# A change to a kernel

A Trainium2 kernel in raw Bass. Each change is traced through the code before it is run; then its result is given, and at the end why.

## The inputs

From the reference program:

~~~python
D_MODEL = 1024
BATCH = 1
SEQ = 256
DEPTH = 1
PLE_DIM = 256
EPS = 1e-6
ROPE_THETA = 10000.0
MOBA_HEADS = 8
MOBA_HEAD_DIM = 64
MOBA_BLOCK = 256
MOBA_TOPK = 3
MOBA_Q_CHUNK = 16
MOBA_WIDTH = MOBA_HEADS * MOBA_HEAD_DIM
MLA_HEADS = 8
MLA_Q_LORA = 256
MLA_KV_LORA = 128
MLA_NOPE_DIM = 64
MLA_ROPE_DIM = 32
MLA_V_DIM = 64
MLA_QK_DIM = MLA_NOPE_DIM + MLA_ROPE_DIM
MLA_WIDTH = MLA_HEADS * MLA_V_DIM
MLA_Q_BLOCK = 128
N_EXPERTS = 32
TOP_K = 4
D_EXPERT = 1024
SWIGLU_LIMIT = 7.0
SWIGLU_ALPHA = 1.702
EXPERT_ROW_BLOCK = 128
IN_SPLITS = (MOBA_WIDTH, MOBA_WIDTH, MOBA_WIDTH, MLA_Q_LORA, MLA_KV_LORA, MLA_ROPE_DIM, D_MODEL, D_MODEL)
D_IN = 3 * MOBA_WIDTH + MLA_Q_LORA + MLA_KV_LORA + MLA_ROPE_DIM + 2 * D_MODEL
CHUNK = 64
N_MEM = 256
MEM_HEADS = 4
MEM_HEAD_DIM = D_MODEL // MEM_HEADS
MIX_WIDTH = D_MODEL
HG_WIDTH = MIX_WIDTH // 2
HG_HEADS = 4
HG_HEAD_DIM = HG_WIDTH // HG_HEADS
SB_WIDTH = MIX_WIDTH - HG_WIDTH
SB_HEADS = 8
SB_BLOCK = 128
D_FF = 2816
def setup_inputs(seed=0):
    out = dict(first_inputs(seed))
    for name, value in second_inputs(seed + 1).items():
        if name != "x":
            out[name + "_2"] = value
    return out
def setup_inputs(seed=0):
    import zlib
    import numpy as np
    out = dict(_drawn_inputs(seed))
    spreads = {}
    factors = {'moba_q_norm': 3.197,
     'moba_k_norm': 4.007,
     'mla_q_lat_norm': 8.0,
     'mla_kv_lat_norm': 4.194,
     'mla_q_norm': 3.175,
     'mla_k_norm': 4.929,
     'b_gate_up': 8.0,
     'b_down': 8.0,
     'g_ple': 8.0,
     'ffn1_norm_2': 7.203,
     'mix_norm_2': 3.469,
     'hg_gnorm_2': 8.0,
     'sb_gnorm_2': 29.698,
     'mem_q_norm_2': 8.0,
     'mem_kv_norm_2': 8.0,
     'ffn2_norm_2': 22.838}
    for name, (base, spread) in spreads.items():
        noise = np.random.default_rng([zlib.crc32(name.encode()), seed]).standard_normal(out[name].shape)
        drawn = base * np.exp(spread * noise) if base else spread * noise
        out[name] = __import__('jax').numpy.asarray(drawn.astype(out[name].dtype))
    for name, factor in factors.items():
        out[name] = (out[name] * factor).astype(out[name].dtype)
    return out
~~~

## The kernel

This version passes the check below. Parts that the changes do not touch are left out, as marked.

~~~python
from contextlib import ExitStack
from typing import NamedTuple
import numpy as np
# ... lines 4 to 9 stand in the diff
AXX = mybir.AxisListType.X
S, D, EPS = 256, 1024, 1e-6
NE, DE, CAP = 32, 1024, 64
DFF = 2816
STAGE = 99
C_ID, C_CM, C_LT, C_GT, C_ONE, C_IOTA, C_RC, C_RS, C_MC, C_MS, C_HM = (
    0, 128, 256, 384, 512, 640, 704, 768, 832, 864, 896)
C_N = 896 + 8 * 128
def constants():
    c = np.zeros((128, C_N), np.float32)
    p, j = np.arange(128)[:, None], np.arange(128)[None, :]
    c[:, C_ID:C_ID + 128] = p == j
# ... lines 22 to 26 left out
    for half, cc, cs in ((32, C_RC, C_RS), (16, C_MC, C_MS)):
        inv = np.float32(10000.0) ** (-(np.arange(half, dtype=np.float32) / np.float32(half)))
        ang = np.arange(S, dtype=np.float32)[:, None] * inv.astype(np.float32)[None, :]
        for tt in range(2):
# ... lines 31 to 39 left out
COLV = [("g_mix", 8), ("g_ffn", 8), ("g_ple", 8), ("ffn1_norm_2", 8), ("mix_norm_2", 8), ("mem_q_norm_2", 8),
        ("mem_kv_norm_2", 8), ("ffn2_norm_2", 8), ("mla_q_lat_norm", 2), ("mla_kv_lat_norm", 1), ("hg_lb_raw_2", 8)]
ROWV = [("moba_q_norm", 64), ("moba_k_norm", 64), ("mla_q_norm", 96), ("mla_k_norm", 96), ("b_router", 32),
        ("hg_gnorm_2", 512), ("sb_gnorm_2", 512), ("final_norm_2", 1024)]
def offsets(table):
    at, out = 0, {}
# ... lines 46 to 49 left out
COL, COL_N = offsets(COLV)
ROW, ROW_N = offsets(ROWV)
# ... lines 52 to 57 left out
class Queue:
    def __init__(self, sem):
        self.sem, self.items, self.n, self.seen = sem, [], 0, {}
    def wait(self, *toks):
        for t in toks:
            if t is None:
                continue
            if not isinstance(t, Tok):
                self.wait(*t)
                continue
            s, v = t
            if self.seen.get(id(s), 0) < v:
                self.seen[id(s)] = v
                self.items.append(("wait", s, v))
    def __call__(self, fn, *toks, inc=True):
        self.wait(*toks)
# ... lines 74 to 77 left out
    def dma(self, out, in_, sem, count, *toks):
        self.wait(*toks)
        self.items.append(("dma", out, in_, sem))
        return Tok(sem, count)
    def raw(self, fn):
        self.items.append(("raw", fn))
    @property
    def last(self):
        return Tok(self.sem, self.n)
    def emit(self, eng):
        for it in self.items:
            if it[0] == "wait":
                eng.wait_ge(it[1], it[2])
            elif it[0] == "dma":
                eng.dma_start(it[1], it[2]).then_inc(it[3], 16)
            elif it[0] == "raw":
                it[1](eng)
            else:
# ... lines 96 to 125 stand in the diff
            return v.rearrange(f"p ({names}) -> p {names}", **dict(zip("abcd", shape)))
        st_at = [0]
        def stats(n):
            o = st_at[0]
            st_at[0] += n
            assert st_at[0] <= 640
            return stat[:, o:o + n]
# ... lines 133 to 135 left out
        def bc(ap, shape, *axes):
            for a in axes:
                ap = ap.unsqueeze(a)
            return ap.to_broadcast(shape)
        slot_sem = [sem(f"s_ring{i}") for i in range(NS)]
        slot_n = [0] * NS
        slot_free = [None] * NS
# ... lines 143 to 161 stand in the diff
        def mm(o, l, r, start, stop, *toks, inc=False):
            return T(lambda e: e.matmul(o, l, r, start=start, stop=stop, skip_group_check=True), *toks, inc=inc)
        def tr(o, i, n, *toks, inc=False):
            return T(lambda e: e.transpose(o, i, ident[0:n, 0:n]), *toks, inc=inc)
        def tt(q, o, a, b, op, *toks):
            return q(lambda e: e.tensor_tensor(o, a, b, op), *toks)
        def ts(q, o, a, s1, s2, op0, op1, *toks):
            if op1 is None:
                return q(lambda e: e.tensor_scalar(o, a, s1, None, op0), *toks)
            return q(lambda e: e.tensor_scalar(o, a, s1, s2, op0, op1), *toks)
        def stt(o, a, s, b, op0, op1, *toks):
            return V(lambda e: e.scalar_tensor_tensor(out=o, in0=a, scalar=s, in1=b, op0=op0, op1=op1), *toks)
        def tt_stt(q, o, a, s, b, *toks):
            return stt(o, a, s, b, ALU.mult, ALU.add, *toks)
        def act(o, i, f, *toks, **kw):
            return A(lambda e: e.activation(o, i, f, **kw), *toks)
# ... lines 178 to 181 left out
        def copy(q, o, i, *toks):
            if q is A:
                return A(lambda e: e.copy(o, i), *toks)
            return q(lambda e: e.tensor_copy(o, i), *toks)
        def rsqrt(ss, n, width, *toks):
            t = ts(V, ss, ss, 1.0 / n, EPS, ALU.mult, ALU.add, *toks)
            t = act(ss, ss, ACT.Sqrt, t)
            return recip(ss, t)
        class Rot:
            def __init__(self, banks):
                self.b, self.i = list(banks), 0
            def next(self):
                b = self.b[self.i % len(self.b)]
                self.i += 1
# ... lines 196 to 201 stand in the diff
                    for h in range(2):
                        o = PS[:, b, c * 256 + h * 128:c * 256 + h * 128 + 128]
# ... lines 204 to 209 stand in the diff
                else:
                    g = bc(colv[:, gcol + c0:gcol + c0 + m], [128, m, 256], 2)
                    t = tt(V, o, pv, g, ALU.mult, t, toks)
                bank_free[b] = [t]
                out_t.append(t)
            return out_t
        def norm_scale(src, dst, *toks):
            ss = stats(2)
            ts_ = [act(dst[:, h, :], src[:, h, :], ACT.Square, toks, accum_out=ss[:, h:h + 1]) for h in range(2)]
            t = rsqrt(ss, D, 2, ts_)
# ... lines 220 to 251 stand in the diff
                done.append(t2)
            return done
        s_x, s_c, s_misc = sem("s_x"), sem("s_c"), [sem(f"s_m{i}") for i in range(12)]
        misc_at = [0]
        def misc(o, i, *toks):
            s = s_misc[misc_at[0]]
            misc_at[0] += 1
            return G.dma(o, i, s, 16, *toks)
# ... lines 260 to 262 left out
        rowv_in = misc(rowv[:, :], d["rowv"][0:1, :].partition_broadcast(128) if False else d["rowv"].to_broadcast([128, ROW_N]))
        def R(name, n):
            return rowv[:, ROW[name]:ROW[name] + n]
        consts = [cst_in, colv_in, rowv_in]
        def finish(tok):
            s_out = sem("s_out")
            SP.dma(out.rearrange("(h p) n -> p h n", p=128), x[:, :, :], s_out, 16, tok)
            SP.wait(Tok(s_out, 16))
# ... lines 271 to 276 stand in the diff
        cc = W(3072, 2, 416)
# ... lines 278 to 286 stand in the diff
                       lambda h, n0, n, ps, t: copy(A, va[:, h, n0:n0 + n], ps, t))
        t_c = gemm_tok(xT, 8, w_in, 1536, 416, all8,
                       lambda h, n0, n, ps, t: copy(A, cc[:, h, n0:n0 + n], ps, t))
        t_g = gemm_tok(xT, 8, w_in, 1952, 2048, all8,
                       lambda h, n0, n, ps, t: act(gates[:, h, n0:n0 + n], ps, ACT.Sigmoid, t))
        def headnorm(v, g, dd, sc, *toks):
            ss = stats(g)
# ... lines 294 to 298 left out
        def rope(x1, x2, cos, sin, shape, sc, *toks):
            n = int(np.prod(shape[1:]))
            a, b, c_, e_ = (W(sc + i * n, *shape[1:]) for i in range(4))
            t1 = tt(V, a, x1, cos, ALU.mult, *toks)
            t2 = tt(V, b, x2, sin, ALU.mult, *toks)
# ... lines 304 to 325 left out
        def attention(qf, kf, vf, scale, yo, t_in, t_buf):
            order = [(h % 2) * 4 + h // 2 for h in range(8)]
            s1 = PS[:, 0:4, :].rearrange("p b (j k) -> p (b j) k", j=2)
            s0 = PS[:, 4:6, :].rearrange("p b (j k) -> p (b j) k", j=4)
            for h in range(8):
                o = order[h]
                tk = mm(s1[:, o, :], qf(h, 1), kf(h, 0, 256), True, True, t_in, *bank_free[0:6])
                tk = mm(s0[:, o, :], qf(h, 0), kf(h, 0, 128), True, True, inc=(h == 7))
            cm = bc(C(C_CM, 128), [128, 8, 128], 1)
            ta = tt(V, s1[:, :, 128:256], s1[:, :, 128:256], cm, ALU.add, tk)
            tb = tt(V, s0, s0, cm, ALU.add, tk)
            mx, sm = stats(16), stats(16)
            tc = red(mx[:, 0:8], s1, ALU.max, ta)
            td = red(mx[:, 8:16], s0, ALU.max, tb)
            te = ts(V, mx, mx, -scale, None, ALU.mult, None, tc, td)
            tf = []
            for o in range(8):
                tf.append(act(P1[:, o, :], s1[:, o, :], ACT.Exp, te, t_buf, bias=mx[:, o:o + 1], scale=scale,
                              accum_out=sm[:, o:o + 1]))
                tf.append(act(P0[:, o, :], s0[:, o, :], ACT.Exp, te, bias=mx[:, 8 + o:9 + o], scale=scale,
                              accum_out=sm[:, 8 + o:9 + o]))
            tg = recip(sm, tf)
            t1 = tt(V, P1, P1, bc(sm[:, 0:8], [128, 8, 256], 2), ALU.mult, tg)
            t0 = tt(V, P0, P0, bc(sm[:, 8:16], [128, 8, 128], 2), ALU.mult, tg)
            for o in range(8):
                tr(s1[:, o, 0:128], P0[:, o, :], 128, t0, t1, tf)
                tr(s1[:, o, 128:256], P1[:, o, 0:128], 128)
                tk = tr(s0[:, o, :], P1[:, o, 128:256], 128, inc=(o == 7))
            ta = copy(A, PT0, s1, tk, t_buf)
            tb = copy(V, PT1, s0, tk, t_buf)
            for b in range(6):
                bank_free[b] = [ta, tb]
            yv = PS[:, 6:8, :].rearrange("p b (j q) -> p (b j) q", j=2)
            for h in range(8):
                o, pb = order[h], (h % 2) * 64
# ... lines 361 to 382 stand in the diff
        tb = rsqrt(ss[:, 2:4], 128, 2, tl2)
        tn = []
        for h in range(2):
# ... lines 386 to 394 stand in the diff
        t2 = copy(V, kb4[:, :, :, 64:96], bc(cc[:, :, 384:416], [128, 2, 8, 32], 2), t_c)
        SC2 = SC + 3072
        tq = headnorm(qb, 16, 96, SC2, t_qb, t_kv, T.last)
        tk_ = headnorm(kb, 16, 96, SC2 + 1536, t1, t2)
# ... lines 399 to 404 left out
        t_kT = []
        for g in range(8):
            b = all8.next()
            for j in range(2):
                hh = 2 * g + j
                src = qb4 if hh < 8 else kb4
                for h in range(2):
                    t = tr(PS[0:96, b, j * 256 + h * 128:j * 256 + h * 128 + 128], src[:, h, hh % 8, :], 128,
                           tq, tk_, bank_free[b], inc=(j == 1 and h == 1))
            t = copy(A if g % 2 else V, qkT[0:96, 2 * g:2 * g + 2, :],
                     PS[0:96, b, :].rearrange("p (j t) -> p j t", j=2), t, t_ya)
            bank_free[b] = [t]
# ... lines 417 to 427 stand in the diff
        def residual(scale=None):
            def f(h, n0, n, ps, t):
                o = x[:, h, n0:n0 + n]
                if scale is None:
# ... lines 432 to 438 stand in the diff
        t_wr = misc(W(WR, 8, 32), rows(d["w_router"], 0, 8, 0, 32))
        t_p = misc(W(20480, 2, 256), d["p"].rearrange("(h p) n -> p h n", p=128))
        bgu, bd, wr = Wt[0:32, BGU:BGU + 2048], Wt[0:32, BD:BD + 1024], W(WR, 8, 32)
        hn = W(0, 2, D)
        t_hn = norm_scale(x, hn, t_x, t_qkT)
        t_hT = turn(hn, 8, xT, COL["g_ffn"], all8, t_hn, t_x, T.last)
        lgx, rep = W(18688, 2, 36), W(18768, 2, 36)
        mask, coef, coefo, rm = W(18848, 2, 32), W(18912, 2, 32), W(18976, 2, 32), W(19040, 2, 32)
        m8, nmx, sm = W(19104, 2, 8), stats(2), stats(2)
        cT = Wt[0:32, 19136:19136 + 256]
        cnt = Wt[0:1, 19392:19392 + 33].bitcast(I32)
# ... lines 450 to 457 stand in the diff
        bank_free[b] = [t_lg]
        tw = []
        for h in range(2):
            t = V(lambda e, h=h: e.max(out=m8[:, h, :], in_=lgx[:, h, 0:32]), t_lg)
            t1 = ts(V, nmx[:, h:h + 1], m8[:, h, 0:1], -1.0, None, ALU.mult, None, t)
            t2 = V(lambda e, h=h: e.memset(m8[:, h, 4:8], -2e38), t)
            t3 = V(lambda e, h=h: e.match_replace(out=rep[:, h, :], in_to_replace=m8[:, h, :],
                                                  in_values=lgx[:, h, :], imm_value=-3e38), t2, t_fill)
# ... lines 466 to 480 left out
        t1 = stt(rm, rk, 1.0, mask, ALU.add, ALU.mult, t)
# ... lines 482 to 484 left out
        bank_free[b] = [t_cnx]
# ... lines 486 to 489 left out
        bank_free[b] = [t_cT]
        XG = [W(2048, 8, 256), W(4096, 8, 256)]
        PG = [W(6144 + 512 * i, 2, 4, 64) for i in range(2)]
# ... lines 493 to 499 left out
        BY, BG, BU, BDN, BM = 0, 4, 5, 6, 7
# ... lines 501 to 521 left out
        def spread(g, i):
            for h in range(2):
                t = tr(PS[:, BDN, h * 128:(h + 1) * 128], PCf[g % 2][:, h, i, :], 128, t_P[g], bank_free[BDN],
                       inc=(h == 1))
# ... lines 526 to 528 left out
        def gate_up(n):
            g, i = n // 4, n % 4
            first = [t_XG[g], t_bgu, bank_free[BG], bank_free[BU]]
            one_e = ident[0:32, n:n + 1].to_broadcast([32, 64])
            for bank, c0 in ((BG, 0), (BU, DE)):
                for hf in range(2):
# ... lines 535 to 541 stand in the diff
                               s.ap[:, 0, c0 + hf * 512:c0 + hf * 512 + 512], False, k == 7, s.tok,
                               inc=(bank == BU and hf == 1))
                release(s, t)
            t_gu[n] = t
        def glu(n):
            t1 = ts(V, gm, PS[:, BG, :], 7.0, None, ALU.min, None, t_gu[n], A.last)
            t2 = act(sg, gm, ACT.Sigmoid, t1, V.last, scale=1.702)
            t3 = ts(V, uc, PS[:, BU, :], 7.0, -7.0, ALU.min, ALU.max, t_gu[n])
            t4 = tt(V, sg, gm, sg, ALU.mult, t2)
            t5 = stt(hh, uc, 1.0, sg, ALU.add, ALU.mult, t3, t4, t_HT.get(n - 1))
            bank_free[BG], bank_free[BU] = [t1], [t3]
            return t5
        def turn_h(n, t_h):
            for j in range(4):
                t = tr(PS[:, BM, j * 128:(j + 1) * 128], hh[:, j * 128:(j + 1) * 128], 128, t_h, bank_free[BM],
                       inc=(j == 3))
            t = copy(A, HT[n % 2], PS[:, BM, :].rearrange("p (j s) -> p j s", j=4), t)
            bank_free[BM] = [t]
# ... lines 560 to 566 stand in the diff
                        t = mm(PS[dh * 64:dh * 64 + 64, BDN, :], HT[n % 2][:, kc % 4, (kc // 4) * 64:(kc // 4) * 64 + 64],
                               s.ap[:, kk, dh * 512:(dh + 1) * 512], kc == 0, kc == 7, s.tok, t_HT[n],
                               bank_free[BDN], inc=(kk == 1 and dh == 1))
                release(s, t)
            t = copy(A, YR[n % 2], PS[:, BDN, :], t, t_comb.get(n - 2))
# ... lines 572 to 605 left out
        t_x = [tt(V, x[:, h, dh * 512:(dh + 1) * 512], PS[:, BY + 2 * h + dh, :], x[:, h, dh * 512:(dh + 1) * 512],
                  ALU.add, t_comb[NE - 1]) for h in range(2) for dh in range(2)]
        o_dma, o_pe, o_v, o_a = [sem("o_dma0"), sem("o_dma1")], sem("o_pe"), sem("o_v"), sem("o_a")
        o_go = {id(q): sem(f"o_go{i}") for i, q in enumerate((T, V, A))}
        o_bias = sem("o_bias")
        ob, oh = [W(2048, 2, 8, 128), W(4096, 2, 8, 128)], W(6144, 8, 256)
# ... lines 612 to 628 left out
        def spill_sp(e, n):
# ... lines 630 to 634 left out
            for j in range(8):
                if j >= 2:
                    e.wait_ge(o_pe, 1 + j - 1)
                for i in range(2):
                    src = d["w_gate_up"][bass.ds(n, 1), :, i * DE + j * 128:i * DE + j * 128 + 128]
                    e.dma_start(ob[j % 2][:, i, :, :], src.rearrange("a (k p) m -> p (a k) m", p=128)).then_inc(o_dma[j % 2], 16)
            for j in range(4):
                e.wait_ge(o_pe, 8 + j if j < 2 else 9 + j - 1)
                src = d["w_down"][bass.ds(n, 1), j * 256:(j + 1) * 256, :]
                e.dma_start(ob2[j % 2], src.rearrange("a (k p) m -> p (a k) m", p=128)).then_inc(o_dma[j % 2], 16)
            e.wait_ge(o_v, 2 + 8 * 5 + 4)
        def spill_pe(e, n):
            started(T, e)
            e.wait_ge(o_bias, 16)
            e.transpose(PS[:, 5, 0:16], obr, ident[0:16, 0:16]).then_inc(o_pe, 1)
            for j in range(8):
                e.wait_ge(o_dma[j % 2], 32 * (j // 2 + 1))
# ... lines 652 to 659 stand in the diff
                e.wait_ge(o_dma[j % 2], 128 + 16 * (j // 2 + 1))
                for kk in range(2):
                    for h in range(2):
                        for nb in range(2):
                            m = e.matmul(PS[:, 2 * h + nb, :], oh[:, 2 * j + kk, h * 128:(h + 1) * 128],
                                         ob2[j % 2][:, kk, nb * 512:(nb + 1) * 512],
                                         start=(j == 0 and kk == 0), stop=(j == 3 and kk == 1))
# ... lines 667 to 690 left out
        def spill_a(e, n):
            started(A, e)
            for j in range(8):
                e.wait_ge(o_v, 2 + 5 * j + 1)
                e.activation(osg, ogm, ACT.Sigmoid, scale=1.702).then_inc(o_a, 1)
        for q, f in ((SP, spill_sp), (T, spill_pe), (V, spill_v), (A, spill_a)):
            q.wait(t_cnx)
            q.raw(spill(f, [*t_x, *(t for i in range(4, 8) for t in bank_free[i])]))
        t_x = V(lambda e: e.drain())
        for i in range(8):
            bank_free[i] = [t_x]
        def normed(gcol, *toks):
            v = W(0, 2, D)
            t = norm_scale(x, v, toks, T.last, V.last)
# ... lines 705 to 748 stand in the diff
            for h in range(2):
                for nb in range(2):
                    t2 = r(h, nb * 512, 512, PS[:, 4 + 2 * h + nb, :], t)
                    bank_free[4 + 2 * h + nb] = [t2]
# ... lines 753 to 762 stand in the diff
            def feat(c, ps, t):
                if c < 4:
                    return copy(V, hq[:, c:c + 2, :], ps, t)
                return act(kk_[:, c - 4:c - 2, :], ps, ACT.Sigmoid, t)
            t_f = gemm_feat(xT, 8, w2, 0, 8, all8, feat, t_n)
            t_i = gemm_tok(xT, 8, w2, 1024, 512, all8, lambda h, n0, n, ps, t: copy(A, hi[:, h, n0:n0 + n], ps, t))
            t_gt = gemm_tok(xT, 8, w2, 1536, 512, all8,
                            lambda h, n0, n, ps, t: act(hgt[:, h, n0:n0 + n], ps, ACT.Silu, t))
# ... lines 771 to 776 left out
            t1 = tt(V, lb, ra, mxx, ALU.subtract, t)
            t2 = tt(V, eb, rb, mxx, ALU.subtract, t)
# ... lines 779 to 862 left out
            SBS = 64 ** -0.5
            gt = C(C_GT, 128)
            t_w, t_po = None, []
            for g in range(2):
# ... lines 867 to 907 left out
                for r in range(4):
                    a_, j_, hd = r % 2, r // 2, 4 * g + r
                    vc = slice(hd * 64, hd * 64 + 64)
                    mm(PS[:, 6, vc], b0_[:, a_, j_, 0:128], sv[:, 0, vc], True, True, ta, tb, t_sv,
                       bank_free[6], bank_free[7])
                    mm(PS[:, 7, vc], b0_[:, a_, j_, 128:256], sv[:, 0, vc], True, False)
# ... lines 914 to 933 stand in the diff
                    for k in range(2):
                        t = mm(sv_[:, h * 4 + hd, :], qT[:, 2 * hd + k, h * 128:(h + 1) * 128], kT[:, 2 * hd + k, :],
                               k == 0, k == 1, t_q, t_kT, *bank_free[0:4], inc=(h == 1 and hd == 3 and k == 1))
            sc = 256 ** -0.5
            mx, sm = stats(8), stats(8)
            t1 = red(mx, sv_, ALU.max, t)
            t1 = ts(V, mx, mx, -sc, None, ALU.mult, None, t1)
            te = [act(P[:, j, :], sv_[:, j, :], ACT.Exp, t1, t_x, bias=mx[:, j:j + 1], scale=sc,
                      accum_out=sm[:, j:j + 1]) for j in range(8)]
# ... lines 943 to 947 left out
            for k in range(2):
                for hp in range(2):
                    b = all8.next()
                    for j in range(2):
                        for h in range(2):
                            t2 = tr(PS[:, b, j * 256 + h * 128:j * 256 + h * 128 + 128],
                                    P[:, h * 4 + 2 * hp + j, k * 128:(k + 1) * 128], 128, t, bank_free[b],
                                    inc=(j == 1 and h == 1))
                    t2 = copy(A if hp else V, PT[:, k, 2 * hp:2 * hp + 2, :],
                              PS[:, b, :].rearrange("p (j t) -> p j t", j=2), t2)
                    bank_free[b] = [t2]
                    t_PT.append(t2)
            t_oT = []
            for hd in range(4):
                b = all8.next()
                for j in range(2):
                    for k in range(2):
# ... lines 965 to 976 stand in the diff
            t_x = tt(V, x[:, :, :], v, bc(R("final_norm_2", D), [128, 2, D], 1), ALU.mult, t)
        finish(t_x)
        with nc.Block() as block:
            block.sync(SP.emit)
            block.tensor(T.emit)
# ... lines 982 to 987 stand in the diff
    a = {k: np.asarray(v) for k, v in inputs.items()}
    arrays = {}
    for n in BIG:
        v = a[n]
        while v.shape[0] == 1:
            v = v[0]
        arrays[n] = np.ascontiguousarray(v)
# ... lines 995 to 1004 stand in the diff
~~~

## The check

Each version is built for the chip and then run in the instruction-level simulator with its race detector on. The run must end, and the outputs must be finite and agree with the reference within bounds. A version can fail by a data race, a semaphore race, a deadlock, NaN or inf, wrong values, a read of memory that it has not written, or a refusal by the build. The simulator fills memory that was never written with NaN and refuses most reads of bytes that still belong to an earlier tile. The race detector takes semaphore waits and drains, with what follows from them, as order. Queue order serves between TensorE's matmuls and transposes, except in the row-tile case below; on another engine it does not order a compute instruction's write after an earlier compute instruction's read, whatever the distance. It also counts as data races, when nothing orders them, two engines on one PSUM bank and 32-partition quadrant, reads included; two matmuls from different row tiles of one tiling mode into one bank and quadrant; and two Pool instructions in which different Q7 cores both read or both write the same 16 partitions, the cores being counted from each operand's start partition. A wait on an engine's compute instruction covers its earlier compute instructions. Most reads of SBUF or PSUM bytes last written under another tensor's name are refused, padding included.

## Change 1, to the kernel above

~~~diff
--- before.py
+++ after.py
@@ -4,6 +4,7 @@
 import concourse.bass as bass
 from concourse import mybir
 F32 = mybir.dt.float32
+F32R = mybir.dt.float32r
 I32 = mybir.dt.int32
 ALU = mybir.AluOpType
 ACT = mybir.ActivationFunctionType
@@ -96,30 +97,53 @@
                 ins = it[1](eng)
                 if it[2]:
                     ins.then_inc(self.sem, 1)
-NS = 10
+NS = 9
 SLOT = 2048
 WN = 22400
-def build(nc, d, out):
+AHEAD, AHEAD_RAW = 3, 7
+class Part(NamedTuple):
+    name: str
+    expert: int | None
+    k0: int
+    k: int
+    c0: int
+    n: int
+    split: bool
+def build(nc, d, out, plan):
+    dry = plan is None
+    plan = [] if dry else plan
     ctx = ExitStack()
     with ctx:
         def sb(name, shape, dt=F32):
             return ctx.enter_context(nc.sbuf_tensor(name, shape, dt))
         def sem(name):
             return ctx.enter_context(nc.semaphore(name))
-        ring_t = sb("ring", [128, NS * SLOT])
-        Wt = sb("work", [128, WN])
-        x = sb("xres", [128, 2, D])
-        xT = sb("xT", [128, 8, S])
-        cst = sb("cst", [128, C_N])
-        colv = sb("colv", [128, COL_N])
-        rowv = sb("rowv", [128, ROW_N])
-        stat = sb("stat", [128, 640])
+        at = [-(-nc.sbuf_base // 64) * 64]
+        def place_at(name, n, *types):
+            o = at[0]
+            at[0] += -(-4 * n // 64) * 64
+            return [nc.alloc_sbuf_tensor_at(f"{name}{i}", [128, n], t, offset=o) for i, t in enumerate(types)]
+        ring_t, ring_r = place_at("ring", NS * SLOT, F32, F32R)
+        Wt, Wr = place_at("work", WN, F32, F32R)
+        (x_t,) = place_at("xres", 2 * D, F32)
+        (xr_t,) = place_at("xr", 4 * D, F32R)
+        (cst,) = place_at("cst", C_N, F32)
+        (colv,) = place_at("colv", COL_N, F32)
+        (rowv,) = place_at("rowv", ROW_N, F32)
+        (stat,) = place_at("stat", 640, F32)
+        assert at[0] <= nc.sbuf_usable_end, (at[0], nc.sbuf_usable_end)
+        x = x_t[:, :].rearrange("p (h n) -> p h n", h=2)
+        xr = xr_t[:, :].rearrange("p (s c t) -> p s c t", s=2, c=8)
         PS = ctx.enter_context(nc.psum_tensor("PS", [128, 8, 512], F32))
         T, V, A, G, SP = (Queue(sem(n)) for n in ("s_pe", "s_dve", "s_act", "s_pool", "s_sp"))
         def W(o, *shape):
+            return view(Wt, o, shape)
+        def R32(o, *shape):
+            return view(Wr, o, shape)
+        def view(tensor, o, shape):
             n = int(np.prod(shape))
             assert o + n <= WN, (o, n)
-            v = Wt[:, o:o + n]
+            v = tensor[:, o:o + n]
             if len(shape) == 1:
                 return v
             names = " ".join("abcd"[:len(shape)])
@@ -143,19 +167,60 @@
         ring_at = [0]
         class Slot:
             pass
-        def load(src, k, n):
+        queued = []
+        def take():
             i = ring_at[0] % NS
+            if slot_free[i] == "busy":
+                return None
+            free = slot_free[i]
+            slot_free[i] = "busy"
             ring_at[0] += 1
-            assert slot_free[i] != "busy" and k * n <= SLOT
+            return i, free
+        def fetch(p):
+            got = take()
+            if got is None:
+                return False
+            i, free = got
             s = Slot()
-            s.i = i
-            s.ap = ring_t[:, i * SLOT:i * SLOT + k * n].rearrange("p (k n) -> p k n", k=k)
+            s.i, s.split = [i], p.split
+            n = p.k * p.n
+            assert n <= SLOT
+            def at_slot(t, j):
+                return t[:, j * SLOT:j * SLOT + n].rearrange("p (k n) -> p k n", k=p.k)
+            w = d[p.name] if p.expert is None else d[p.name][p.expert]
             slot_n[i] += 1
-            s.tok = SP.dma(s.ap, src, slot_sem[i], 16 * slot_n[i], slot_free[i])
-            slot_free[i] = "busy"
-            return s
+            s.ap = at_slot(ring_t, i)
+            s.tok = SP.dma(s.ap, rows(w, p.k0, p.k, p.c0, p.n), slot_sem[i], 16 * slot_n[i], free)
+            if p.split:
+                got = take()
+                assert got is not None
+                j, free = got
+                s.i.append(j)
+                s.hi, s.lo = at_slot(ring_r, j), at_slot(ring_r, i)
+                raw, hi32 = ring_t[:, i * SLOT:i * SLOT + n], ring_r[:, j * SLOT:j * SLOT + n].bitcast(F32)
+                t = copy(A, ring_r[:, j * SLOT:j * SLOT + n], raw, s.tok, free)
+                s.tok = tt(V, ring_r[:, i * SLOT:i * SLOT + n], raw, hi32, ALU.subtract, t, s.tok, free)
+            queued.append(s)
+            return True
+        used = [0]
+        def room(p):
+            return all(slot_free[(ring_at[0] + i) % NS] != "busy" for i in range(2 if p.split else 1))
+        def load(name, k0, k, c0, n, expert=None, split=True):
+            p = Part(name, expert, k0, k, c0, n, split)
+            i = used[0]
+            used[0] += 1
+            if dry:
+                plan.append(p)
+            assert plan[i] == p, (plan[i], p)
+            while len(queued) < len(plan):
+                q = plan[len(queued)]
+                if len(queued) > i + (AHEAD if q.split else AHEAD_RAW) or not room(q):
+                    break
+                fetch(q)
+            return queued[i]
         def release(slot, tok):
-            slot_free[slot.i] = tok
+            for i in slot.i:
+                slot_free[i] = tok
         def rows(w, k0, nk, c0, n):
             return w[k0 * 128:(k0 + nk) * 128, c0:c0 + n].rearrange("(k p) n -> p k n", p=128)
         bank_free = [[] for _ in range(8)]
@@ -196,6 +261,7 @@
                 return b
         def turn(src, nch, dst, gcol, banks, *toks):
             out_t = []
+            two = isinstance(dst, tuple)
             for c0 in range(0, nch, 2):
                 b, m = banks.next(), min(2, nch - c0)
                 for c in range(m):
@@ -204,6 +270,20 @@
                         t = tr(o, src[:, h, (c0 + c) * 128:(c0 + c + 1) * 128], 128, toks, bank_free[b],
                                inc=(c == m - 1 and h == 1))
                 pv = PS[:, b, 0:m * 256].rearrange("p (c t) -> p c t", c=m)
+                if two:
+                    hi, lo = (v[:, c0:c0 + m, :] for v in dst)
+                    if gcol is None:
+                        t = copy(A, hi, pv, t, toks)
+                        done = [tt(V, lo, pv, hi.bitcast(F32), ALU.subtract, t)]
+                    else:
+                        gs = [colv[:, gcol + c0 + c:gcol + c0 + c + 1] for c in range(m)]
+                        for c in range(m):
+                            t1 = act(hi[:, c, :], pv[:, c, :], ACT.Identity, t, toks, scale=gs[c])
+                        done = [stt(lo[:, c, :], pv[:, c, :], gs[c], hi[:, c, :].bitcast(F32), ALU.mult,
+                                    ALU.subtract, t1) for c in range(m)]
+                    bank_free[b] = done
+                    out_t += done
+                    continue
                 o = dst[:, c0:c0 + m, :]
                 if gcol is None:
                     t = copy(A if (c0 // 2) % 2 else V, o, pv, t, toks)
@@ -220,32 +300,46 @@
             return [ts(V, dst[:, h, :], src[:, h, :], ss[:, h:h + 1], None, ALU.mult, None, t) for h in range(2)]
         def gemm_tok(lT, nk, w, c0, ncols, banks, evac, *toks, blk=512):
             done = []
+            two = isinstance(lT, tuple)
             for n0 in range(0, ncols, blk):
                 n = min(blk, ncols - n0)
                 kper = min(nk, SLOT // n)
-                slots = [load(rows(w, k, min(kper, nk - k), c0 + n0, n), min(kper, nk - k), n)
-                         for k in range(0, nk, kper)]
+                slots = [load(w, k, min(kper, nk - k), c0 + n0, n, split=two) for k in range(0, nk, kper)]
                 for h in range(2):
                     b = banks.next()
+                    hs = slice(h * 128, (h + 1) * 128)
                     for k in range(nk):
-                        s = slots[k // kper]
-                        t = mm(PS[:, b, 0:n], lT[:, k, h * 128:(h + 1) * 128], s.ap[:, k % kper, :],
-                               k == 0, k == nk - 1, s.tok, toks, bank_free[b], inc=(k == nk - 1))
+                        s, kk = slots[k // kper], k % kper
+                        first, last = k == 0, k == nk - 1
+                        wait = (s.tok, toks, bank_free[b])
+                        o = PS[:, b, 0:n]
+                        if two:
+                            mm(o, lT[0][:, k, hs], s.hi[:, kk, :], first, False, *wait)
+                            mm(o, lT[0][:, k, hs], s.lo[:, kk, :], False, False)
+                            t = mm(o, lT[1][:, k, hs], s.hi[:, kk, :], False, last, inc=last)
+                        else:
+                            t = mm(o, lT[:, k, hs], s.ap[:, kk, :], first, last, *wait, inc=last)
+                    if h == 1:
+                        for s in slots:
+                            release(s, t)
                     t2 = evac(h, n0, n, PS[:, b, 0:n], t)
                     bank_free[b] = [t2]
                     done.append(t2)
-                for s in slots:
-                    release(s, t)
             return done
+        def features(o, s, j, rT, nk, *toks):
+            js = slice(j * 128, (j + 1) * 128)
+            for k in range(nk):
+                mm(o, s.hi[:, k, js], rT[0][:, k, :], k == 0, False, s.tok, toks)
+                mm(o, s.hi[:, k, js], rT[1][:, k, :], False, False)
+                t = mm(o, s.lo[:, k, js], rT[0][:, k, :], False, k == nk - 1, inc=(k == nk - 1))
+            return t
         def gemm_feat(rT, nk, w, c0, nch, banks, evac, *toks):
             done = []
             for c in range(0, nch, 2):
-                s = load(rows(w, 0, nk, c0 + c * 128, 256), nk, 256)
+                s = load(w, 0, nk, c0 + c * 128, 256)
                 b = banks.next()
                 for j in range(2):
-                    for k in range(nk):
-                        t = mm(PS[:, b, j * 256:(j + 1) * 256], s.ap[:, k, j * 128:(j + 1) * 128], rT[:, k, :],
-                               k == 0, k == nk - 1, s.tok, toks, bank_free[b], inc=(j == 1 and k == nk - 1))
+                    t = features(PS[:, b, j * 256:(j + 1) * 256], s, j, rT, nk, toks, bank_free[b])
                 release(s, t)
                 t2 = evac(c, PS[:, b, :].rearrange("p (c t) -> p c t", c=2), t)
                 bank_free[b] = [t2]
@@ -271,6 +365,8 @@
         all8 = Rot(range(8))
         xs = W(12096, 2, D)
         t_xs = norm_scale(x, xs, x_in)
+        xT = (xr[:, 0, :, :], xr[:, 1, :, :])
+        xT32 = tuple(v.bitcast(F32) for v in xT)
         t_xT = turn(xs, 8, xT, COL["g_mix"], all8, t_xs, consts)
         qk = W(0, 2, 1024)
         va = W(2048, 2, 512)
@@ -278,9 +374,9 @@
         gates = W(3904, 2, 2048)
         qkT = W(8000, 16, 256)
         SC = 12096
-        yT = W(18240, 2, 4, 256)
+        yT = [(R32(o, 4, 256), R32(o + 1024, 4, 256)) for o in (18240, SC)]
         kv = W(20288, 2, 1024)
-        w_in = d["w_in"]
+        w_in = "w_in"
         t_q = gemm_tok(xT, 8, w_in, 0, 1024, all8,
                        lambda h, n0, n, ps, t: copy(A, qk[:, h, n0:n0 + n], ps, t), t_xT)
         t_v = gemm_tok(xT, 8, w_in, 1024, 512, all8,
@@ -361,22 +457,23 @@
                 ya = yv[pb:pb + 64, h // 2, :]
                 mm(ya, vf(0, h), PT0[:, o, :], True, False, ta, tb, bank_free[6], bank_free[7])
                 tk = mm(ya[:, 128:256], vf(1, h), PT1[:, o, :], False, True, inc=(h == 7))
-            tk = copy(V, yo, yv, tk)
+            tk = copy(A, yo[0], yv, tk)
+            tk = tt(V, yo[1], yv, yo[0].bitcast(F32), ALU.subtract, tk)
             bank_free[6] = bank_free[7] = [tk]
             return tk
         def qa(h, q):
             return qkT[(h % 2) * 64:(h % 2) * 64 + 64, h // 2, q * 128:(q + 1) * 128]
         def ka(h, k0, k1):
             return qkT[(h % 2) * 64:(h % 2) * 64 + 64, 4 + h // 2, k0:k1]
-        t_ya = attention(qa, ka, lambda k, h: va[:, k, h * 64:(h + 1) * 64], 64 ** -0.5, yT[:, 0, :, :],
+        t_ya = attention(qa, ka, lambda k, h: va[:, k, h * 64:(h + 1) * 64], 64 ** -0.5, yT[0],
                          [t_qkT, t_v], [t_qkT, T.last])
         qb, kb = W(0, 16, 96), W(SC, 16, 96)
         qb2 = W(0, 2, 768)
         qb4, kb4 = W(0, 2, 8, 96), W(SC, 2, 8, 96)
-        lat = W(18240 + 1024, 2, 384)
+        lat = W(2048, 2, 384)
         latT = W(SC + 3072, 3, 256)
         ss = stats(4)
-        tl = [act(lat[:, h, 0:256], cc[:, h, 0:256], ACT.Square, t_c, accum_out=ss[:, h:h + 1]) for h in range(2)]
+        tl = [act(lat[:, h, 0:256], cc[:, h, 0:256], ACT.Square, t_c, t_ya, accum_out=ss[:, h:h + 1]) for h in range(2)]
         tl2 = [act(lat[:, h, 256:384], cc[:, h, 256:384], ACT.Square, t_c, accum_out=ss[:, 2 + h:3 + h])
                for h in range(2)]
         ta = rsqrt(ss[:, 0:2], 256, 2, tl, tl2)
@@ -386,9 +483,9 @@
             tn.append(ts(V, lat[:, h, 0:256], cc[:, h, 0:256], ss[:, h:h + 1], None, ALU.mult, None, ta))
             tn.append(ts(V, lat[:, h, 256:384], cc[:, h, 256:384], ss[:, 2 + h:3 + h], None, ALU.mult, None, tb))
         t_lat = turn(lat, 3, latT, COL["mla_q_lat_norm"], all8, tn, t_ya)
-        t_qb = gemm_tok(latT, 2, d["w_uq"], 0, 768, all8,
+        t_qb = gemm_tok(latT, 2, "w_uq", 0, 768, all8,
                         lambda h, n0, n, ps, t: copy(A, qb2[:, h, n0:n0 + n], ps, t, t_qkT), t_lat, blk=384)
-        t_kv = gemm_tok(latT[:, 2:3, :], 1, d["w_ukv"], 0, 1024, all8,
+        t_kv = gemm_tok(latT[:, 2:3, :], 1, "w_ukv", 0, 1024, all8,
                         lambda h, n0, n, ps, t: copy(A, kv[:, h, n0:n0 + n], ps, t), t_lat)
         kv4 = W(20288, 2, 8, 128)
         t1 = copy(V, kb4[:, :, :, 0:64], kv4[:, :, :, 0:64], t_kv, t_ya)
@@ -417,11 +514,11 @@
             t_kT.append(t)
         t_yb = attention(lambda h, q: qkT[0:96, h, q * 128:(q + 1) * 128],
                          lambda h, k0, k1: qkT[0:96, 8 + h, k0:k1],
-                         lambda k, h: kv4[:, k, h, 64:128], 96 ** -0.5, yT[:, 1, :, :], [t_kT], [t_kT])
+                         lambda k, h: kv4[:, k, h, 64:128], 96 ** -0.5, yT[1], [t_kT], [t_kT])
         ga, gb = gates[:, :, 0:1024], gates[:, :, 1024:2048]
-        t_ba = gemm_tok(yT[:, 0, :, :], 4, d["w_branch_a"], 0, 1024, all8,
+        t_ba = gemm_tok(yT[0], 4, "w_branch_a", 0, 1024, all8,
                         lambda h, n0, n, ps, t: tt(V, ga[:, h, n0:n0 + n], ps, ga[:, h, n0:n0 + n], ALU.mult, t), t_ya, t_g)
-        t_bb = gemm_tok(yT[:, 1, :, :], 4, d["w_branch_b"], 0, 1024, all8,
+        t_bb = gemm_tok(yT[1], 4, "w_branch_b", 0, 1024, all8,
                         lambda h, n0, n, ps, t: tt(V, gb[:, h, n0:n0 + n], ps, gb[:, h, n0:n0 + n], ALU.mult, t), t_yb)
         t = tt(V, ga, ga, gb, ALU.add, t_ba, t_bb)
         t_m = turn(ga, 8, xT, None, all8, t)
@@ -432,7 +529,7 @@
                     return tt(V, o, ps, o, ALU.add, t)
                 return stt(o, ps, scale, o, ALU.mult, ALU.add, t)
             return f
-        t_x = gemm_tok(xT, 8, d["w_out"], 0, 1024, all8, residual(), t_m)
+        t_x = gemm_tok(xT, 8, "w_out", 0, 1024, all8, residual(), t_m)
         BGU, BD, WR = 15360, 17408, 18432
         t_bgu = misc(Wt[0:32, BGU:BGU + 2048], d["b_gate_up"], t_ba, t_bb)
         t_bd = misc(Wt[0:32, BD:BD + 1024], d["b_down"])
@@ -450,8 +547,10 @@
         b = all8.next()
         for h in range(2):
             for k in range(8):
-                t = mm(PS[:, b, h * 32:(h + 1) * 32], xT[:, k, h * 128:(h + 1) * 128], wr[:, k, :], k == 0, k == 7,
-                       t_hT, t_wr, bank_free[b], inc=(h == 1 and k == 7))
+                for i in range(2):
+                    t = mm(PS[:, b, h * 32:(h + 1) * 32], xT32[i][:, k, h * 128:(h + 1) * 128], wr[:, k, :],
+                           k == 0 and i == 0, k == 7 and i == 1, t_hT, t_wr, bank_free[b],
+                           inc=(h == 1 and k == 7 and i == 1))
         t_fill = V(lambda e: e.memset(lgx[:, :, 32:36], -2e38))
         t_lg = tt(V, lgx[:, :, 0:32], PS[:, b, 0:64].rearrange("p (h e) -> p h e", h=2),
                   bc(R("b_router", 32), [128, 2, 32], 1), ALU.add, t)
@@ -535,7 +634,7 @@
                     mm(PS[hf * 64:hf * 64 + 64, bank, :], one_e, bgu[:, c0 + hf * 512:c0 + hf * 512 + 512],
                        True, False, first)
             for k in range(8):
-                s = load(d["w_gate_up"][n, k * 128:(k + 1) * 128, :].unsqueeze(1), 1, 2048)
+                s = load("w_gate_up", k, 1, 0, 2048, expert=n, split=False)
                 for bank, c0 in ((BG, 0), (BU, DE)):
                     for hf in range(2):
                         t = mm(PS[hf * 64:hf * 64 + 64, bank, :], XG[g % 2][:, k, i * 64:(i + 1) * 64],
@@ -560,7 +659,7 @@
             t_HT[n] = t
         def down(n):
             for kp in range(4):
-                s = load(rows(d["w_down"][n], 2 * kp, 2, 0, 1024), 2, 1024)
+                s = load("w_down", 2 * kp, 2, 0, 1024, expert=n, split=False)
                 for kk in range(2):
                     kc = 2 * kp + kk
                     for dh in range(2):
@@ -652,8 +751,9 @@
                 e.wait_ge(o_v, 2 + 5 * j)
                 for i in range(2):
                     for k in range(8):
-                        m = e.matmul(PS[:, 4, i * 256:(i + 1) * 256], ob[j % 2][:, i, k, :], xT[:, k, :],
-                                     start=(k == 0), stop=(k == 7))
+                        for z in range(2):
+                            m = e.matmul(PS[:, 4, i * 256:(i + 1) * 256], ob[j % 2][:, i, k, :], xT32[z][:, k, :],
+                                         start=(k == 0 and z == 0), stop=(k == 7 and z == 1))
                 m.then_inc(o_pe, 1)
             e.wait_ge(o_v, 2 + 5 * 8)
             for j in range(4):
@@ -705,44 +805,47 @@
             return turn(v, 8, xT, gcol, all8, t, T.last)
         if STAGE >= 3:
             t_n = normed(COL["g_ple"], t_x)
-            sgate, pT = W(2048, 2, 1024), W(20992, 2, 256)
+            sgate, pT = W(2048, 2, 1024), (R32(20992, 2, 256), R32(21504, 2, 256))
             t_pT = turn(W(20480, 2, 256), 2, pT, None, all8, t_p)
-            t_sg = gemm_tok(xT, 8, d["w_ple_gate"], 0, 1024, all8,
+            t_sg = gemm_tok(xT, 8, "w_ple_gate", 0, 1024, all8,
                             lambda h, n0, n, ps, t: act(sgate[:, h, n0:n0 + n], ps, ACT.Sigmoid, t), t_n)
             def gated(h, n0, n, ps, t):
                 o, q = x[:, h, n0:n0 + n], sgate[:, h, n0:n0 + n]
                 t1 = tt(V, q, ps, q, ALU.mult, t, t_sg)
                 return tt(V, o, o, q, ALU.add, t1)
-            t_x = gemm_tok(pT, 2, d["w_ple_proj"], 0, 1024, all8, gated, t_pT)
+            t_x = gemm_tok(pT, 2, "w_ple_proj", 0, 1024, all8, gated, t_pT)
         def ffn(gcol, w_gu, w_dn, *toks):
             t_n = normed(gcol, *toks)
-            hT = W(2048, 22, 256)
+            hT = (R32(8704, 22, 256), R32(8704 + 5632, 22, 256))
             t_h = []
             for blk in range(DFF // 256):
                 bg, bu = 2 * (blk % 2), 2 * (blk % 2) + 1
+                u, v = W(2048 + 512 * (blk % 2), 512), W(3072 + 512 * (blk % 2), 512)
                 for c0, bk in ((blk * 256, bg), (DFF + blk * 256, bu)):
-                    s = load(rows(w_gu, 0, 8, c0, 256), 8, 256)
+                    s = load(w_gu, 0, 8, c0, 256)
                     for j in range(2):
-                        for k in range(8):
-                            t = mm(PS[:, bk, j * 256:(j + 1) * 256], s.ap[:, k, j * 128:(j + 1) * 128], xT[:, k, :],
-                                   k == 0, k == 7, s.tok, t_n, bank_free[bk], inc=(j == 1 and k == 7))
+                        t = features(PS[:, bk, j * 256:(j + 1) * 256], s, j, xT, 8, t_n, bank_free[bk])
                     release(s, t)
                     if bk == bg:
-                        u = W(7680 + 512 * (blk % 2), 512)
                         t1 = act(u, PS[:, bg, :], ACT.Silu, t, t_h[-2:])
                         bank_free[bg] = [t1]
-                t2 = tt(V, hT[:, 2 * blk:2 * blk + 2, :].rearrange("p c t -> p (c t)"), PS[:, bu, :], u, ALU.mult, t, t1)
+                hv, lv = (z[:, 2 * blk:2 * blk + 2, :].rearrange("p c t -> p (c t)") for z in hT)
+                t2 = tt(V, v, PS[:, bu, :], u, ALU.mult, t, t1, t_h[-2:])
                 bank_free[bu] = [t2]
-                t_h.append(t2)
+                t3 = copy(A, hv, v, t2)
+                t_h.append(tt(V, lv, v, hv.bitcast(F32), ALU.subtract, t3))
             for kp in range(11):
-                s = load(rows(w_dn, 2 * kp, 2, 0, 1024), 2, 1024)
+                s = load(w_dn, 2 * kp, 2, 0, 1024)
                 for kk in range(2):
+                    c = 2 * kp + kk
                     for h in range(2):
-                        for nb in range(2):
-                            b = 4 + 2 * h + nb
-                            t = mm(PS[:, b, :], hT[:, 2 * kp + kk, h * 128:(h + 1) * 128],
-                                   s.ap[:, kk, nb * 512:(nb + 1) * 512], kp == 0 and kk == 0, kp == 10 and kk == 1,
-                                   s.tok, t_h[kp], bank_free[b], inc=(kk == 1 and h == 1 and nb == 1))
+                        hs = slice(h * 128, (h + 1) * 128)
+                        for z, part in ((0, s.hi), (0, s.lo), (1, s.hi)):
+                            for nb in range(2):
+                                b = 4 + 2 * h + nb
+                                t = mm(PS[:, b, :], hT[z][:, c, hs], part[:, kk, nb * 512:(nb + 1) * 512],
+                                       c == 0 and z == 0 and part is s.hi, c == 21 and z == 1,
+                                       s.tok, t_h[kp], bank_free[b], inc=(kk == 1 and h == 1 and z == 1 and nb == 1))
                 release(s, t)
             r = residual(0.5)
             out_t = []
@@ -753,10 +856,10 @@
                     out_t.append(t2)
             return out_t
         if STAGE >= 4:
-            t_x = ffn(COL["ffn1_norm_2"], d["ffn1_w_gu_2"], d["ffn1_w_down_2"], t_x)
+            t_x = ffn(COL["ffn1_norm_2"], "ffn1_w_gu_2", "ffn1_w_down_2", t_x)
         if STAGE >= 5:
             t_n = normed(COL["mix_norm_2"], t_x)
-            w2 = d["w_in_2"]
+            w2 = "w_in_2"
             hq, kk_, bb = W(2048, 4, 256), W(3072, 4, 256), W(4096, 4, 256)
             sq_, sk = W(5120, 4, 256), W(6144, 4, 256)
             hi, hgt, sv = W(7168, 2, 512), W(8192, 2, 512), W(9216, 2, 512)
@@ -914,20 +1017,20 @@
                     t_w = mm(PS[:, 7, vc], b1_[:, a_, j_, :], sv[:, 1, vc], False, True, inc=(r == 3))
             t_ms = out_norm(6, 8, 512, "sb_gnorm_2", 10240, t_w, t_mh)
             t_m = turn(mixed, 8, xT, None, all8, t_ms, t_mh, T.last)
-            t_x = gemm_tok(xT, 8, d["w_out_2"], 0, 1024, all8, residual(), t_m)
+            t_x = gemm_tok(xT, 8, "w_out_2", 0, 1024, all8, residual(), t_m)
         if STAGE >= 6:
-            mem, mT = W(2048, 2, D), W(6144, 8, 256)
-            ms_ = W(4096, 2, D)
+            mem, mT = W(2048, 2, D), (R32(4096, 8, 256), R32(6144, 8, 256))
+            ms_ = W(0, 2, D)
             kT, vm, qT = W(8192, 8, 256), W(10240, 2, 1024), W(12288, 8, 256)
-            P, PT, oT = W(14336, 8, 256), W(16384, 2, 4, 256), W(18432, 8, 256)
+            P, PT, oT = W(14336, 8, 256), W(16384, 2, 4, 256), mT
             t_mem = misc(mem, d["mem_2"].rearrange("(h p) n -> p h n", p=128), t_x, T.last)
-            t = norm_scale(mem, ms_, t_mem)
+            t = norm_scale(mem, ms_, t_mem, t_x, T.last)
             t_mT = turn(ms_, 8, mT, COL["mem_kv_norm_2"], all8, t)
-            t_kT = gemm_feat(mT, 8, d["mem_w_kv_2"], 0, 8, all8, lambda c, ps, t: copy(A, kT[:, c:c + 2, :], ps, t), t_mT)
-            t_vm = gemm_tok(mT, 8, d["mem_w_kv_2"], 1024, 1024, all8,
+            t_kT = gemm_feat(mT, 8, "mem_w_kv_2", 0, 8, all8, lambda c, ps, t: copy(A, kT[:, c:c + 2, :], ps, t), t_mT)
+            t_vm = gemm_tok(mT, 8, "mem_w_kv_2", 1024, 1024, all8,
                             lambda h, n0, n, ps, t: copy(A, vm[:, h, n0:n0 + n], ps, t))
             t_n = normed(COL["mem_q_norm_2"], t_x)
-            t_q = gemm_feat(xT, 8, d["mem_w_q_2"], 0, 8, all8, lambda c, ps, t: copy(A, qT[:, c:c + 2, :], ps, t), t_n)
+            t_q = gemm_feat(xT, 8, "mem_w_q_2", 0, 8, all8, lambda c, ps, t: copy(A, qT[:, c:c + 2, :], ps, t), t_n)
             sv_ = PS[:, 0:4, :].rearrange("p b (j k) -> p (b j) k", j=2)
             for h in range(2):
                 for hd in range(4):
@@ -965,12 +1068,15 @@
                         c = hd * 256 + j * 128
                         t = mm(PS[:, b, j * 256:(j + 1) * 256], vm[:, k, c:c + 128], PT[:, k, hd, :], k == 0, k == 1,
                                t_PT, t_vm, bank_free[b], inc=(j == 1 and k == 1))
-                t = copy(A, oT[:, 2 * hd:2 * hd + 2, :], PS[:, b, :].rearrange("p (j t) -> p j t", j=2), t)
+                pv = PS[:, b, :].rearrange("p (j t) -> p j t", j=2)
+                hv, lv = (z[:, 2 * hd:2 * hd + 2, :] for z in oT)
+                t = copy(A, hv, pv, t)
+                t = tt(V, lv, pv, hv.bitcast(F32), ALU.subtract, t)
                 bank_free[b] = [t]
                 t_oT.append(t)
-            t_x = gemm_tok(oT, 8, d["mem_w_o_2"], 0, 1024, all8, residual(), t_oT)
+            t_x = gemm_tok(oT, 8, "mem_w_o_2", 0, 1024, all8, residual(), t_oT)
         if STAGE >= 7:
-            t_x = ffn(COL["ffn2_norm_2"], d["ffn2_w_gu_2"], d["ffn2_w_down_2"], t_x)
+            t_x = ffn(COL["ffn2_norm_2"], "ffn2_w_gu_2", "ffn2_w_down_2", t_x)
         if STAGE >= 8:
             v = W(0, 2, D)
             t = norm_scale(x, v, t_x, T.last)
@@ -982,6 +1088,7 @@
             block.vector(V.emit)
             block.scalar(A.emit)
             block.gpsimd(G.emit)
+    return plan
 def kernel(**inputs):
     import concourse.bacc as bacc
     from concourse.bass_utils import run_bass_kernel_spmd
@@ -995,10 +1102,12 @@
     arrays["cst"] = constants()
     arrays["colv"] = np.ascontiguousarray(np.concatenate([a[n].reshape(-1, 128).T for n, _ in COLV], axis=1))
     arrays["rowv"] = np.ascontiguousarray(np.concatenate([a[n].reshape(1, -1) for n, _ in ROWV], axis=1))
-    nc = bacc.Bacc("TRN2", target_bir_lowering=False, num_devices=1)
-    d = {n: nc.dram_tensor(f"in_{n}", v.shape, mybir.dt.from_np(v.dtype), kind="ExternalInput").ap()
-         for n, v in arrays.items()}
-    out = nc.dram_tensor("out_0", (S, D), F32, kind="ExternalOutput").ap()
-    build(nc, d, out)
+    plan = None
+    for _ in range(2):
+        nc = bacc.Bacc("TRN2", target_bir_lowering=False, num_devices=1)
+        d = {n: nc.dram_tensor(f"in_{n}", v.shape, mybir.dt.from_np(v.dtype), kind="ExternalInput").ap()
+             for n, v in arrays.items()}
+        out = nc.dram_tensor("out_0", (S, D), F32, kind="ExternalOutput").ap()
+        plan = build(nc, d, out, plan)
     r = run_bass_kernel_spmd(nc, [{f"in_{n}": v for n, v in arrays.items()}], core_ids=[0])
     return r.results[0]["out_0"].reshape(1, S, D)
~~~

### Trace

1. Diff in order.
 - F32R is added. NS goes 10→9, and `Part`, `plan`, AHEAD 3 and AHEAD_RAW 7 are new.
 - SBUF is placed by hand. `ring_t`/`ring_r` and `Wt`/`Wr` share bytes; `xr` holds hi and lo.
 - `load` becomes take/fetch/room/load, with an A copy and a V subtract per split part.
 - `turn` writes a hi/lo pair. `gemm_tok`, `features` and `gemm_feat` issue three products.
 - `xT`, `yT` (18240 and SC) and `lat` (2048) move. Attention output is split.
 - Weight arguments become names. Router and spill run twice, over `xT32`.
 - `pT`, `hT`, `u`, `v`, `mT`, `ms_` and `oT` move. The FFN is split. The driver builds twice.

2. Space. In bytes: ring 73728, work 89600, xres 8192, xr 16384, cst 7680, colv 75·4=300 rounded to 320, rowv 2400·4=9600, stat 2560. The sum is 208064. The old sum is 81920+89600+8192+8192+7680+300+9600+2560=208044. Usable SBUF is about 208 KiB, so about 4,800 remain. One dropped slot pays for the doubled xT.

3. Can `load` return `queued[i]` before it exists? In the dry pass parts are fetched one at a time. In `gemm_tok` with n=512, nk=8, kper=4, there are two parts, so four ring slots. For the second, two are busy and two of the other seven are needed. Slots are taken and released in ring order, so the free ones follow on. Experts hold raw parts up to i+7, eight slots, and a following split part is held back by AHEAD 3 until it is at most i+3. If it is not queued by its own load, nothing beyond it is queued and at most one earlier part is busy. The last FFN load, kp=10, holds one part. `queued[i]` always exists.

4. Hazards in a split slot. First trip: i=0, j=1. DMA raises slot_sem[0] to 16; `copy(A, ring_r[...j...], raw, s.tok, free)` waits for it and for j's old PE reader; the V subtract waits `t, s.tok, free` and overwrites slot 0 in place over the same elements. A's read of raw is complete by `t`. Middle trip: the next DMA into slot i waits for the PE token that `release` put in both slots. PE had waited for V, which had waited for the DMA. Thus the next increment of slot_sem[i] cannot meet the old wait; hi slots get no DMA and leave `slot_n` alone. The last trip has the same chain.

5. Names. `raw` is read under ring_t after a DMA under ring_t. `s.hi` and `s.lo` are written and read under ring_r; `hi32` is a bitcast of it. Unsplit parts write ring_t before reading it. `xT32` is a bitcast of the one tensor xr. yT, hT, pT, mT and oT are all written through R32 and read through R32. Later W users at those places (wr, bgu, qT, P, PT) write before their printed reads. Some expert and mixer scratch lines are left out, so nothing is claimed for them.

6. Deadlock through prefetch? The early A and V operations wait for a DMA whose `free` token belongs to a PE instruction already traced. Each wait points backwards in one tracing order. The parts for `w_ple_gate` may be fetched before the spill, but the spill has its own o_ semaphores and uses work memory, not the ring. No cycle appears in the printed lines.

7. `turn` pair. A writes `hi` from bank b, then V reads the same bank with `t1` (last A token) or `t` as its wait. The two engines are never on the bank together, and `bank_free[b] = done` holds V tokens. The lo write into xT waits for PE transposes, which complete after earlier PE reads of xT since matmuls complete in program order by the Trainium skill's TensorE page. `pv*g - hi` has the right sign.

8. Attention. P1, P0, PT0 and PT1 need 2048+1024+2048+1024=6144 columns, just SC..18240 if placed there (their lines are left out). Does yT[1] at 12096..14144 destroy a live operand? Its A write waits for `tk`, the last value matmul, behind all transposes and PT reads. V's lo follows A. In the first call yT[0] is 18240..20288, ending where kv starts.

9. `lat` at 2048..2816 overlies va 2048..3072. Its first writer now waits `t_c, t_ya`; t_ya follows the PE reads of va. cc starts at 3072 and qb2 ends at 1536. The later A operation follows the same wait, and V waits for `ta`. The overlay is closed.

10. Accumulation flags. `features` with j=0 finishes k=7 before j=1 starts at k=0. The start clears only has_written bits for the bank, per the Trainium skill's PSUM page, so the finished columns keep their data. Router: h=0 ends at k=7,i=1 before h=1 starts. Spill: i=0 likewise. FFN down: c=0 starts only with z=0 and `part is s.hi`, the same object in the tuple, once in each of banks 4..7. The second h uses other banks; c=21,z=1 stops.

11. FFN buffers. u is 2048..3072, v 3072..4096, hT 8704..14336 and 14336..19968. There is no overlap. Block 0: A fills u after PE; V writes v after t1; A copies hi; V writes lo. Block 2 reuses u and v while waiting `t_h[-2:]`, blocks 0 and 1; block 0's last token is V after A's read of v. Block 10 waits for 8 and 9. Down waits t_h[kp], kp 0..10. Does mixer scratch above 8704, formerly unused by hT, race with PE's reads? V already waited in residual for the final down matmul, and A waits for t_x in the next norm. Order is there.

12. Memory stage. mem 2048..4096, mT 4096..8192, ms_ 0..2048. `norm_scale(mem, ms_, t_mem, t_x, T.last)` covers old readers of 0..2048, and `normed` later waits T.last, past the transposes of ms_. oT reuses mT after both K and V products were issued on PE; A's write waits for a later PE token. pT ends at 22016, under 22400, and its writes wait for transposes behind the drain.

13. Operands and values. Both matmul operands are F32R in the split products and both are read as F32 in router and spill. hi and lo are written by A and V directly in F32R. Unsplit `latT` gets `split=False` and F32 weights. hi·hi + hi·lo + lo·hi leaves out only lo·lo, which is tiny. The release before evacuation in gemm_tok concerns ring slots, not the bank.

14. Forecast: pass. The riskiest new access is V's in-place write of a ring slot over the raw weights; the wait `t, s.tok, free` closes it. What remains is builder acceptance of the aliased F32R placement and left-out scratch lines that might read bytes last written under Wr.

Verdict before the run: it passes the check (chance of passing: 77 in 100).

### Result

The version passed the check.

## Why change 1 passed

A near version failed with a data race:

~~~text
PsumBankConflict: PSUM bank conflict (core 0): DVE READ(PS) and the earlier Activation READ(PS) both use PSUM bank 0, partitions 0-31, and nothing orders them: the earlier instruction is Activation instruction #6 and engine DVE is only synchronized with Activation instructions through #5.
Prior Instruction I-5993 : ACT Activation out=[dt.float32r@xr0_54_set+256:[[4096, 128], [1, 256]]] in=[dt.float32@PS_set+256:[[4096, 128], [1, 256]], 0, dt.float32@colv0_56_set+1:[[75, 128], [1, 1]], 0] func=ActivationFunctionType.Identity  update:S[s_act]++1
[cut]
~~~

From that version to this one:

~~~diff
--- before.py
+++ after.py
@@ -13,5 +13,5 @@
 NE, DE, CAP = 32, 1024, 64
 DFF = 2816
-STAGE = 1
+STAGE = 99
 C_ID, C_CM, C_LT, C_GT, C_ONE, C_IOTA, C_RC, C_RS, C_MC, C_MS, C_HM = (
     0, 128, 256, 384, 512, 640, 704, 768, 832, 864, 896)
@@ -198,5 +198,5 @@
                 s.i.append(j)
                 s.hi, s.lo = at_slot(ring_r, j), at_slot(ring_r, i)
-                raw, hi32 = ring_t[:, i * SLOT:i * SLOT + n], ring_t[:, j * SLOT:j * SLOT + n]
+                raw, hi32 = ring_t[:, i * SLOT:i * SLOT + n], ring_r[:, j * SLOT:j * SLOT + n].bitcast(F32)
                 t = copy(A, ring_r[:, j * SLOT:j * SLOT + n], raw, s.tok, free)
                 s.tok = tt(V, ring_r[:, i * SLOT:i * SLOT + n], raw, hi32, ALU.subtract, t, s.tok, free)
@@ -277,10 +277,9 @@
                         done = [tt(V, lo, pv, hi.bitcast(F32), ALU.subtract, t)]
                     else:
-                        done = []
+                        gs = [colv[:, gcol + c0 + c:gcol + c0 + c + 1] for c in range(m)]
                         for c in range(m):
-                            g = colv[:, gcol + c0 + c:gcol + c0 + c + 1]
-                            t1 = act(hi[:, c, :], pv[:, c, :], ACT.Identity, t, toks, scale=g)
-                            done.append(stt(lo[:, c, :], pv[:, c, :], g, hi[:, c, :].bitcast(F32), ALU.mult,
-                                            ALU.subtract, t1))
+                            t1 = act(hi[:, c, :], pv[:, c, :], ACT.Identity, t, toks, scale=gs[c])
+                        done = [stt(lo[:, c, :], pv[:, c, :], gs[c], hi[:, c, :].bitcast(F32), ALU.mult,
+                                    ALU.subtract, t1) for c in range(m)]
                     bank_free[b] = done
                     out_t += done
~~~

The easiest place to break was the gain branch of `turn`, where ScalarE and VectorE both read one PSUM bank. The rule, from the task's check and the Trainium skill's PSUM page, is that two engines on one bank and quadrant collide, reads included.

In the near version the loop issued `act` for c=0, `stt` for c=0, `act` for c=1, `stt` for c=1. The first `stt` waited only for its own `t1`; the second `act` waited for `t, toks`, not for that `stt`. So `act` on `pv[:, 1, :]` could meet `stt` on `pv[:, 0, :]`. The message fits: the earlier Activation reads `PS_set+256` and writes `xr0_54_set+256`, both c=1 offsets, with the scale from colv column 1; it is Activation instruction #6 while DVE is synchronized through #5. The DVE instruction's id is cut; it is likely the c=0 `stt`.

Here all `act` calls of the bank come first, and `done = [stt(... t1) for c in range(m)]` uses the last `t1`, which covers the earlier ones. The bank's next PE writer waits for `bank_free[b] = done`. The near version also read `hi32` through `ring_t` where A wrote `ring_r`; the check's rule on another tensor's name refuses that, though this message does not show it.

On a chip. No chip run of this version is shown, and a pass in the simulator leaves that open.

The trace in hindsight. The forecast was right. Step 7 decided it: it names the shared bank and the last A token, though it never spells out that both `act` calls precede both `stt` calls. Step 5 closed the `hi32` line, a bitcast of `ring_r`. The remaining difference, `STAGE` 1 to 99, only adds the later stages; the fault lies in the first `turn`, before any printed `STAGE` test. One detail of step 5 is false: `bgu` at 15360..17408 lies on no bytes written earlier through `R32`, while the unlisted `bd` at 17408..18432 overlaps yT[0] from 18240; both are filled by DMA.

Step 13 rests on an unstated assumption: "hi·hi + hi·lo + lo·hi leaves out only lo·lo" holds if F32R keeps lo exactly, which nothing printed shows or refutes; the value check passed.

Steps 5, 8 and 14 rested partly on left-out lines, and step 2 on an assumed usable size. The pass settles the builder's acceptance of the aliased F32R placement and, in the simulator only and for the paths that this run took, the doubt about scratch bytes.

To carry over. When a loop over parts of one PSUM bank alternates ScalarE and VectorE, check that each VectorE access waits for the last ScalarE access to that bank, not just for its own part's, or that the next part's ScalarE access waits for it.
